# Two-layer trunk with gated convolution and several attentions over two token groups

A Trainium2 kernel in Tile, and a series of changes to it. Each change is traced through the code, then its result is given.

The kernel runs two layers over a 1024-token group "p" and a 512-token group "s": a normed input projection, attention and convolution branches, and an output projection added to the residual. The projections use a high and a low part of each operand in three TensorE matmuls that accumulate in PSUM, while ScalarE and VectorE evacuate PSUM and, with GpSimd, split and normalise. Intermediate stacks, gates and hidden states go through DRAM tiles held in `S`. Apart from those of the `const` pool, SBUF and PSUM tiles come from tagged rings whose sizes stand in `BUF_TABLE`, and tiles of one tag are first written in code order. Queued work in `BG` (norm steps, rope tables) and `TAIL` (stack transposes) is traced mostly inside the matmul groups through `mid`, and `ahead` drains `BG` before it loads the next operand.

## The inputs

The reference program's inputs, by name, type and shape:

~~~text
x_prompt: float32 [1, 1024, 1024]
x_sample: float32 [1, 512, 1024]
mem_prompt: float32 [1, 256, 1024]
mem_sample: float32 [1, 256, 1024]
norm_g: float32 [2, 1024]
w_in: float32 [2, 1024, 3840]
w_out: float32 [2, 1280, 1024]
mem_norm_g: float32 [2, 1024]
w_mem_kv: float32 [2, 1024, 512]
mem_qk_g: float32 [2, 2, 64]
conv_w: float32 [1, 3, 512]
swa_qk_g: float32 [1, 2, 64]
swa_sink: float32 [1, 8]
ax_qk_g: float32 [1, 2, 64]
diff_qk_g: float32 [1, 2, 64]
diff_lambda: float32 [1, 4, 64]
diff_subln_g: float32 [1, 128]
~~~

## The kernel

This version passes the check below. Parts that the changes do not touch are left out, as marked.

~~~python
import math
from contextlib import ExitStack
import concourse.bass as bass
import concourse.tile as tile
from concourse import mybir
from concourse._compat import with_exitstack
from concourse.masks import make_identity
F32 = mybir.dt.float32
F32R = mybir.dt.float32r
ACTF = mybir.ActivationFunctionType
ALU = mybir.AluOpType
AXL = mybir.AxisListType
PSUM = bass.MemoryType.PSUM
DRAM = bass.MemoryType.DRAM
D = 1024
KT = D // 128
HD = 64
WINDOW = 128
GRID_W = 64
EPS = 1e-6
NEG = -1e30
TMAX = 1024
GROUPS = {"p": 1024, "s": 512}
L0_CHUNKS = (
    [("kv", 0), ("q", 0), ("z", 4), ("q", 1), ("z", 6), ("mq", 0), ("z", 8)]
    + [x for c in range(4) for x in (("gch", c), ("gbz", c))]
)
L1_CHUNKS = [
    ("kv", 0), ("q", 0), ("z", 0), ("q", 1), ("z", 2),
    ("dk", 0), ("dq", 0), ("dv", 0), ("z", 4), ("dk", 1), ("dq", 1), ("dv", 1), ("z", 6),
    ("mq", 0), ("z", 8),
]
CHUNKS = [L0_CHUNKS, L1_CHUNKS]
BUF_TABLE = {
    "act": 16, "whi": 6, "wlo": 6, "wraw": 3, "xh": 3, "grow": 1, "stk": 4, "bw": 6, "tb": 2, "sm": 12, "nm": 8, "sx": 6, "su": 12, "sk": 4, "s4": 2,
    "e": 4, "pthi": 3, "ptlo": 3, "k": 3, "v": 2, "qhh": 2, "qll": 2, "aw": 3,
    "s": 3, "t": 2, "d": 2, "o": 1,
}
TABS = ["swa_q", "swa_k", "ax_q", "ax_k", "diff_q", "diff_k"]
def in_order(tc, chains):
    first = {}
    for n, ins in enumerate(tc.nc.cur_bb.bb.instructions):
        for o in ins.outs:
            t = getattr(o, "bass_ap", None)
            nm = t.tensor.name if t is not None else None
            if nm is not None and nm not in first:
                first[nm] = n, ins
    for tiles in chains.values():
        prev = None
        for _, ins in sorted((first[t.tensor.name] for t in tiles), key=lambda x: x[0]):
            if prev is not None and prev is not ins:
                tc.add_manual_dep(
# ... lines 53 to 58 left out
def trunk_kernel(ctx: ExitStack, tc: tile.TileContext, a: dict, dbg=None):
    nc = tc.nc
    const = ctx.enter_context(tc.tile_pool(name="const", bufs=1))
    sb = ctx.enter_context(tc.tile_pool(name="sb", bufs=1))
    dr = ctx.enter_context(tc.tile_pool(name="dr", bufs=1, space=DRAM))
    psum = ctx.enter_context(tc.tile_pool(name="psum", bufs=1, space=PSUM))
    BUFS = dict(BUF_TABLE)
    chains = {}
    def ring(pool, shape, dt, tag, nm, stream=""):
        t = pool.tile(shape, dt, tag=tag, name=nm, bufs=BUFS[tag])
        chains.setdefault((tag, stream), []).append(t)
        return t
    def bw(nm):
        return ring(sb, [128, 512], F32, "bw", nm)
    def aw(nm):
        return ring(sb, [128, 512], F32, "aw", nm)
    def et(nm):
        return ring(sb, [128, 1024], F32, "e", nm)
    def small(n, nm):
        return sb.tile([128, n], F32, tag="sm", name=nm, bufs=BUFS["sm"])
    def smalla(n, nm):
        return ring(sb, [128, n], F32, nm, nm)
    def tabt(n, nm):
        return ring(sb, [128, 256], F32, "tb", nm)[:, 0:n]
    def f32(ap):
        return ap.bitcast(F32)
    def dma(out, in_):
        nc.sync.dma_start(
            out=f32(out) if out.dtype == F32R else out, in_=f32(in_) if in_.dtype == F32R else in_
        )
    ident_r = const.tile([128, 128], F32R, name="ident_r")
    ident = f32(ident_r)
    ident0 = ring(sb, [128, 256], F32, "tb", "ident0")[:, 0:128]
    make_identity(nc, ident0)
    nc.vector.tensor_copy(out=ident_r, in_=ident0)
    mhalf = const.tile([128, 16], F32, name="mhalf")
    nc.vector.memset(mhalf, -0.5)
    ones = const.tile([128, 2], F32, name="ones")
    nc.vector.memset(ones, 1.0)
    wmask = const.tile([128, 2, 128], F32, name="wmask")
    nc.sync.dma_start(out=wmask, in_=a["wmask"].rearrange("s p j -> p s j"))
    nsink = const.tile([128, 8], F32, name="nsink")
    nc.sync.dma_start(out=nsink, in_=a["swa_sink"][0].partition_broadcast(128))
    nc.vector.tensor_scalar(out=nsink, in0=nsink, scalar1=-1.0, scalar2=None, op0=ALU.mult)
    convw = const.tile([128, 4, 3], F32, name="convw")
    nc.sync.dma_start(out=convw, in_=a["conv_w"])
    mg = const.tile([128, 2, 2, HD], F32, name="mg")
    nc.sync.dma_start(out=mg, in_=a["mem_qk_g"].partition_broadcast(128))
    gsub = const.tile([128, 1], F32, name="gsub")
    nc.sync.dma_start(out=gsub, in_=a["diff_subln_g"].rearrange("o p -> p o"))
    lam_init = 0.8 - 0.6 * math.exp(-0.3 * 1)
    nc.vector.tensor_scalar(out=gsub, in0=gsub, scalar1=0.5 * (1.0 - lam_init), scalar2=None, op0=ALU.mult)
    lamb = const.tile([128, 1], F32, name="lamb")
    lv = tabt(4 * HD, "lv").rearrange("p (k d) -> p k d", k=4)
    nc.sync.dma_start(out=lv, in_=a["diff_lambda"][0].partition_broadcast(128))
    lpr = tabt(2 * HD, "lpr").rearrange("p (a d) -> p a d", a=2)
    nc.vector.tensor_tensor(out=lpr, in0=lv[:, 0:4:2, :], in1=lv[:, 1:4:2, :], op=ALU.mult)
    ls = small(2, "ls")
    nc.vector.tensor_reduce(out=ls, in_=lpr, axis=AXL.X, op=ALU.add)
    nc.scalar.activation(out=ls, in_=ls, func=ACTF.Exp)
    nc.vector.tensor_tensor(out=lamb, in0=ls[:, 0:1], in1=ls[:, 1:2], op=ALU.subtract)
    nc.vector.tensor_scalar(out=lamb, in0=lamb, scalar1=lam_init, scalar2=None, op0=ALU.add)
    tab = {}
    def rope_table(nm):
        i = TABS.index(nm)
        g2 = tabt(2 * HD, "g2").rearrange("p (a d) -> p a d", a=2)
        nc.sync.dma_start(out=g2, in_=a["rope_g"][i].partition_broadcast(128))
        cs = ring(sb, [128, 1024], F32, "xh", "cs").rearrange("p (t a d) -> p t a d", t=8, a=2)
        nc.sync.dma_start(out=cs, in_=a["rope"][1 if nm.startswith("ax") else 0])
        nc.gpsimd.tensor_tensor(
            out=cs, in0=cs, in1=g2.unsqueeze(1).to_broadcast([128, 8, 2, HD]), op=ALU.mult
        )
        tab[nm] = dr.tile([128, 8, 2, HD], F32, name=f"tab_{nm}")
        nc.sync.dma_start(out=tab[nm], in_=cs)
    S = {}
    for g, T in GROUPS.items():
        for l in range(2):
            hq = {0: [("q", 0), ("q", 1), ("mq", 0)], 1: [("q", 0), ("q", 1), ("dq", 0), ("dq", 1), ("dk", 0), ("dk", 1), ("mq", 0)]}[l]
            for k in hq:
                S[g, l, *k] = dr.tile([128, 4, T], F32R, name=f"st_{g}{l}{k[0]}{k[1]}")
            S[g, l, "k", 0] = dr.tile([128, 2, T], F32R, name=f"st_{g}{l}k")
            S[g, l, "v", 0] = dr.tile([128, 2, T // 128, 128], F32R, name=f"v_{g}{l}")
            S[g, l, "mk", 0] = dr.tile([128, 4, 256], F32R, name=f"mk_{g}{l}")
            S[g, l, "mv", 0] = dr.tile([128, 4, 2, 128], F32R, name=f"mv_{g}{l}")
            if l:
                for i in range(2):
                    S[g, l, "dv", i] = dr.tile([128, 2, T // 128, 256], F32R, name=f"dv_{g}{l}{i}")
            S[g, l, "zg"] = dr.tile([128, 10, T], F32, name=f"zg_{g}{l}")
            S[g, l, "y"] = dr.tile([128, 10, T], F32, name=f"y_{g}{l}")
        S[g, "x1"] = dr.tile([T, D], F32, name=f"x1_{g}")
        for l in range(2):
            S[g, l, "h"] = dr.tile([128, KT, T], F32, name=f"h_{g}{l}")
    S["m", 1, "h"] = dr.tile([128, KT, 512], F32, name="h_m1")
    def split(out_hi, out_lo, src, lo_eng):
        nc.scalar.copy(out=out_hi, in_=src)
        lo_eng.tensor_tensor(out=out_lo, in0=src, in1=f32(out_hi), op=ALU.subtract)
    def first(f):
        def g(*args, **kw):
            with tc.high_priority():
                return f(*args, **kw)
        return g
    @first
    def load_w(src, n_pairs):
        hi, lo = [], []
        for kp in range(n_pairs):
            lo_ = ring(sb, [128, 2, 256], F32R, "wlo", "wlo")
            h = ring(sb, [128, 2, 256], F32R, "whi", "whi")
            raw = ring(sb, [128, 2, 256], F32, "wraw", "wraw")
            dma(out=raw, in_=src[kp].rearrange("p (k n) -> p k n", k=2))
            split(h, lo_, raw, nc.gpsimd if kp % 2 else nc.vector)
            hi.append(h)
            lo.append(lo_)
        return hi, lo
    def rstd(out, ss, mul, add):
        n = ss.free_size()
        nc.vector.tensor_scalar(out=ss, in0=ss, scalar1=mul, scalar2=add, op0=ALU.mult, op1=ALU.add)
        e = mhalf[:, 0:n]
        if len(ss.shape) == 3:
            e = e.rearrange("p (a b) -> p a b", a=ss.shape[1])
        nc.gpsimd.tensor_tensor(out=out, in0=ss, in1=e, op=ALU.pow)
    BG = []
    def bg(n=1):
        for _ in range(n):
            if BG:
                with tc.high_priority():
                    BG.pop(0)()
    def norm_steps(rows, grow, put, banks="d"):
        hh = {}
        def vec(t):
            x = ring(sb, [128, 1024], F32, "xh", "x")
            dma(out=x, in_=rows[t])
            h = hh[t] = ring(sb, [128, 1024], F32, "xh", "h")
            ss = small(1, "ss")
            nc.scalar.activation(out=h, in_=x, func=ACTF.Square, accum_out=ss)
            rs = small(1, "rs")
            rstd(rs, ss, 1.0 / D, EPS)
            nc.vector.scalar_tensor_tensor(out=h, in0=x, scalar=rs, in1=grow(), op0=ALU.mult, op1=ALU.mult)
        def tr(t, q):
            ps = ring(psum, [128, 4, 128], F32, banks, "hT")
            for k in range(4):
                kk = 4 * q + k
                nc.tensor.transpose(ps[:, k, :], hh[t][:, kk * 128:(kk + 1) * 128], ident)
            put(t, q, ps)
        v = [lambda t=t: vec(t) for t in range(4)]
        x = [lambda t=t, q=q: tr(t, q) for t in range(4) for q in range(2)]
        return [v[0], v[1], x[0], x[1], v[2], x[2], x[3], v[3], x[4], x[5], x[6], x[7]]
    def new_h():
        return [[None, None] for _ in range(4)]
    def put_act(hs):
        def put(t, q, ps):
            for i in range(2):
                if t == 0:
                    hs[2 * q + i][:] = [ring(sb, [128, 2, 512], F32R, "act", f"h{j}") for j in range(2)]
                hi, lo = hs[2 * q + i]
                sl = slice(t * 128, (t + 1) * 128)
                nc.scalar.copy(out=hi[:, :, sl], in_=ps[:, 2 * i:2 * i + 2, :])
                nc.vector.tensor_tensor(
                    out=lo[:, :, sl], in0=ps[:, 2 * i:2 * i + 2, :], in1=f32(hi[:, :, sl]), op=ALU.subtract
                )
        return put
    def put_dram(dst, tok0):
        def put(t, q, ps):
            ht = bw("ht").rearrange("p (k t) -> p k t", k=4)
            nc.scalar.copy(out=ht, in_=ps)
            dma(out=dst[:, 4 * q:4 * q + 4, tok0 + t * 128:tok0 + (t + 1) * 128], in_=ht)
        return put
    @first
    def load_act(src, n):
        out = []
        for kp in range(n):
            lo = ring(sb, [128, 2, 512], F32R, "act", "alo")
            hi = ring(sb, [128, 2, 512], F32R, "act", "ahi")
            dma(out=lo, in_=src[:, 2 * kp:2 * kp + 2, :])
            for i in range(2):
                split(hi[:, i, :], lo[:, i, :], f32(lo[:, i, :]), nc.gpsimd if i else nc.vector)
            out.append((hi, lo))
        return out
    def mm_a(out, hs, sl, w, mid=None):
        whi, wlo = w
        n = 2 * len(hs)
        for k in range(n):
            hi, lo = hs[k // 2]
            h, l_ = hi[:, k % 2, sl], lo[:, k % 2, sl]
            wh, wl = whi[k // 2][:, k % 2, :], wlo[k // 2][:, k % 2, :]
            nc.tensor.matmul(out=out, lhsT=h, rhs=wh, start=(k == 0), stop=False)
            nc.tensor.matmul(out=out, lhsT=h, rhs=wl, start=False, stop=False)
            nc.tensor.matmul(out=out, lhsT=l_, rhs=wh, start=False, stop=(k == n - 1))
            if mid and k == n // 2 - 1:
                mid()
    def mm_b(out, hs, w, csl, mid=None):
        whi, wlo = w
        n = 2 * len(hs)
        for k in range(n):
            hi, lo = hs[k // 2]
            h, l_ = hi[:, k % 2, :], lo[:, k % 2, :]
            wh, wl = whi[k // 2][:, k % 2, csl], wlo[k // 2][:, k % 2, csl]
            nc.tensor.matmul(out=out, lhsT=wh, rhs=h, start=(k == 0), stop=False)
            nc.tensor.matmul(out=out, lhsT=wh, rhs=l_, start=False, stop=False)
            nc.tensor.matmul(out=out, lhsT=wl, rhs=h, start=False, stop=(k == n - 1))
            if mid and k == n // 2 - 1:
                mid()
    TAIL = []
    def flush(n=0):
        while len(TAIL) > n:
            with tc.high_priority():
                TAIL.pop(0)()
    def between(keep=2):
        if len(TAIL) > keep:
            flush(len(TAIL) - 1)
        else:
            bg()
    def store_stack(t, nh, dst, h0, tok):
        for hp in range(nh // 2):
            st = ring(sb, [128, 2, 2, 128], F32R, "stk", "stk")
            src = t[:, :, 2 * hp:2 * hp + 2, :]
            nc.scalar.copy(out=st[:, :, :, 0:HD], in_=src)
            nc.gpsimd.tensor_tensor(out=st[:, :, :, HD:128], in0=src, in1=f32(st[:, :, :, 0:HD]), op=ALU.subtract)
            def tail(st=st, hp=hp):
                ps = ring(psum, [128, 2, 2, 128], F32R, "d", "stT")
                for h in range(2):
                    for tt in range(2):
                        nc.tensor.transpose(ps[:, h, tt, :], st[:, tt, h, :], ident_r)
                ev = bw("stev").bitcast(F32R).rearrange("p (h t) -> p h t", h=2)
                nc.vector.tensor_copy(out=ev, in_=f32(ps).rearrange("p h t d -> p h (t d)"))
                dma(out=dst[:, h0 + 2 * hp:h0 + 2 * hp + 2, tok:tok + 256], in_=ev)
            TAIL.append(tail)
    @first
    def prep(ps, nh, dst, h0, tok, table=None, gain=None, rq=None):
        raw = bw("raw")[:, 0:2 * nh * HD].rearrange("p (t h d) -> p t h d", t=2, h=nh)
        nc.scalar.copy(out=raw, in_=ps)
        sq = bw("sq")[:, 0:2 * nh * HD].rearrange("p (t h d) -> p t h d", t=2, h=nh)
        nc.scalar.activation(out=sq, in_=raw, func=ACTF.Square)
        ss = small(2 * nh, "ss").rearrange("p (t h) -> p t h", t=2)
        nc.vector.tensor_reduce(out=ss, in_=sq, axis=AXL.X, op=ALU.add)
        if rq is not None:
            t0 = tok // 128
            rstd(rq[:, h0:h0 + nh, t0:t0 + 2].rearrange("p h t -> p t h"), ss, 1.0, HD * EPS)
        else:
            rs = small(2 * nh, "rs").rearrange("p (t h) -> p t h", t=2)
            rstd(rs, ss, 1.0 / HD, EPS)
            nc.vector.tensor_tensor(
                out=raw, in0=raw, in1=rs.unsqueeze(3).to_broadcast([128, 2, nh, HD]), op=ALU.mult
            )
        if gain is not None:
            nc.gpsimd.tensor_tensor(
                out=raw, in0=raw,
                in1=gain.unsqueeze(1).unsqueeze(1).to_broadcast([128, 2, nh, HD]), op=ALU.mult,
            )
            store_stack(raw, nh, dst, h0, tok)
            return
        t0 = tok // 128
        tb = tabt(4 * HD, "tb").rearrange("p (t a d) -> p t a d", t=2, a=2)
        dma(out=tb, in_=tab[table][:, t0:t0 + 2])
        t2 = sq
        for i in range(2):
            o, n = slice(32 * i, 32 * i + 32), slice(32 - 32 * i, 64 - 32 * i)
            nc.gpsimd.tensor_tensor(
                out=t2[:, :, :, o], in0=raw[:, :, :, n],
                in1=tb[:, :, 1, o].unsqueeze(2).to_broadcast([128, 2, nh, 32]), op=ALU.mult,
            )
        nc.gpsimd.tensor_tensor(
            out=raw, in0=raw, in1=tb[:, :, 0, :].unsqueeze(2).to_broadcast([128, 2, nh, HD]), op=ALU.mult
        )
# ... lines 322 to 324 left out
    def put_v(ps, nh, d, dst, t0):
        for h in range(nh):
            vt = ring(sb, [128, 512], F32R, "stk", "vt")[:, 0:4 * d].rearrange("p (t e) -> p t e", t=2)
            hi = vt[:, :, 0:d]
            nc.scalar.copy(out=hi, in_=ps[:, :, h, :])
            nc.vector.tensor_tensor(out=vt[:, :, d:2 * d], in0=ps[:, :, h, :], in1=f32(hi), op=ALU.subtract)
            dma(out=dst[:, h, t0:t0 + 2, :], in_=vt)
    @first
    def silu2(ps, nm):
        th = bw(nm)
        nc.scalar.activation(out=th, in_=ps, func=ACTF.Tanh, scale=0.5)
        nc.vector.scalar_tensor_tensor(out=th, in0=th, scalar=1.0, in1=ps, op0=ALU.add, op1=ALU.mult)
        return th
    def load_g(src):
        box = []
        def get():
            if not box:
                grow = ring(sb, [128, D], F32, "grow", "grow")
                dma(out=grow, in_=src.partition_broadcast(128))
                box.append(grow)
            return box[0]
        return get
    RQ = {}
    def rows_of(src, hf=0):
        return [src[(4 * hf + t) * 128:(4 * hf + t + 1) * 128, :] for t in range(4)]
    def load_h(g, l):
        return [load_act(S[g, l, "h"][:, :, hf * 512:(hf + 1) * 512], 4) for hf in range(GROUPS[g] // 512)]
    def in_proj(g, l, hs, ids, ahead=None):
        T = GROUPS[g]
        nt = T // 128
        for ci in ids:
# ... lines 356 to 359 left out
            if kind in ("z", "gch", "gbz"):
# ... lines 361 to 365 left out
                for hf in range(T // 512):
# ... lines 367 to 382 left out
                    else:
                        z1 = silu2(p1, "z1")
                        if kind == "gbz":
                            yc = bw("yc")
                            nc.gpsimd.tensor_tensor(out=yc, in0=z1, in1=cv, op=ALU.mult)
                            dma(out=S[g, l, "y"][:, i, tsl], in_=yc)
                        else:
                            dma(out=S[g, l, "zg"][:, i + 1, tsl], in_=z1)
                flush()
                continue
            for tp in range(nt // 2):
                ps = ring(psum, [128, 2, 256], F32, "d", "pa")
                for t in range(2):
                    tt = 2 * tp + t
                    start = (g, l, ci) == ("p", 0, 0) and tp < 2
                    mm_a(
                        ps[:, t, :], hs[tt // 4], slice((tt % 4) * 128, (tt % 4 + 1) * 128), w,
                        (lambda: (flush(2), bg(3))) if start else between,
                    )
                tok = tp * 256
                if kind in ("q", "dq", "dk", "mq"):
                    p4 = ps.rearrange("p t (h d) -> p t h d", d=HD)
                    key = (g, l, kind)
                    if kind != "dk" and key not in RQ:
                        nh = 4 if kind == "mq" else 8
                        RQ[key] = const.tile([128, nh, nt], F32, name=f"rq_{g}{l}{kind}")
                    base = {"q": "swa" if l == 0 else "ax", "dq": "diff", "dk": "diff", "mq": ""}[kind]
                    if kind == "mq":
                        prep(p4, 4, S[g, l, "mq", 0], 0, tok, gain=mg[:, l, 0, :], rq=RQ[key])
                    elif kind == "dk":
                        prep(p4, 4, S[g, l, "dk", i], 0, tok, table="diff_k")
                    else:
                        prep(p4, 4, S[g, l, kind, i], 0, tok, table=base + "_q", rq=RQ[key][:, 4 * i:4 * i + 4, :])
                elif kind == "kv":
                    put_v(ps[:, :, 128:256].rearrange("p t (h d) -> p t h d", d=HD), 2, HD, S[g, l, "v", 0], 2 * tp)
                    prep(
                        ps[:, :, 0:128].rearrange("p t (h d) -> p t h d", d=HD), 2, S[g, l, "k", 0], 0, tok,
                        table=("swa" if l == 0 else "ax") + "_k",
                    )
                elif kind == "dv":
                    put_v(ps.rearrange("p t (h d) -> p t h d", d=128), 2, 128, S[g, l, "dv", i], 2 * tp)
    INNER, CONV = {}, {}
    def conv_cols(g, c, inner):
        n = len(inner)
        out = []
        for hf in range(n):
            x = inner[hf]
            cv = bw("cv")
            nc.gpsimd.tensor_scalar(
                out=cv, in0=x, scalar1=convw[:, c, 1:2], scalar2=0.5, op0=ALU.mult, op1=ALU.mult
            )
            wl, wr = CW[:, c, 0:1], CW[:, c, 2:3]
            nc.vector.scalar_tensor_tensor(
                out=cv[:, 1:512], in0=x[:, 0:511], scalar=wl, in1=cv[:, 1:512], op0=ALU.mult, op1=ALU.add)
            nc.vector.scalar_tensor_tensor(
                out=cv[:, 0:511], in0=x[:, 1:512], scalar=wr, in1=cv[:, 0:511], op0=ALU.mult, op1=ALU.add)
            if hf > 0:
                nc.vector.scalar_tensor_tensor(
                    out=cv[:, 0:1], in0=inner[hf - 1][:, 511:512], scalar=wl, in1=cv[:, 0:1],
                    op0=ALU.mult, op1=ALU.add)
            if hf < n - 1:
                nc.vector.scalar_tensor_tensor(
                    out=cv[:, 511:512], in0=inner[hf + 1][:, 0:1], scalar=wr, in1=cv[:, 511:512],
                    op0=ALU.mult, op1=ALU.add)
            out.append(cv)
        CONV[g] = out
    CW = const.tile([128, 4, 3], F32, name="convw_half")
    nc.vector.tensor_scalar(out=CW, in0=convw, scalar1=0.5, scalar2=None, op0=ALU.mult)
    def mem_rows():
        return [a[f"mem_{g}"][t * 128:(t + 1) * 128, :] for g in "ps" for t in range(2)]
    def mem_kv(l, hs, ahead=None):
        for ci in range(2):
            if ahead and ci:
                ahead()
            w = load_w(a["w_mem_kv"][l, ci], 4)
            for gi, g in enumerate("ps"):
                ps = ring(psum, [128, 2, 256], F32, "d", "pm")
                for t in range(2):
                    tt = 2 * gi + t
                    mm_a(
                        ps[:, t, :], hs, slice(tt * 128, (tt + 1) * 128), w,
                        between if l else lambda: (flush(2), bg(2)),
                    )
                p4 = ps.rearrange("p t (h d) -> p t h d", d=HD)
                if ci == 0:
                    prep(p4, 4, S[g, l, "mk", 0], 0, 0, gain=mg[:, l, 1, :])
                else:
                    put_v(p4, 4, HD, S[g, l, "mv", 0], 0)
    def load_q(src, shape):
        out = []
        for i, nm in enumerate(("qhh", "qll")):
            t = ring(sb, shape, F32R, nm, nm)
            for r in range(2):
                dma(out=t[64 * r:64 * r + 64], in_=src(slice(64 * i, 64 * i + 64)))
            out.append(t)
        return out
    def scores(out, q2, k):
        nc.tensor.matmul(out=out, lhsT=q2[0], rhs=k, start=True, stop=False)
        nc.tensor.matmul(out=out, lhsT=q2[1], rhs=k, start=False, stop=True)
    def pt_split(ps):
        n = ps.free_size()
        hi = ring(sb, [128, 512], F32R, "pthi", "pthi")[:, 0:n]
        lo = ring(sb, [128, 512], F32R, "ptlo", "ptlo")[:, 0:n]
        nc.scalar.copy(out=hi, in_=ps)
        nc.vector.tensor_tensor(out=lo, in0=ps, in1=f32(hi), op=ALU.subtract)
        return hi, lo
    def fold(o, nm):
        n = o.free_size()
        t = aw(nm)[0:64, 0:n]
        nc.scalar.copy(out=t, in_=o[64:128])
        return t
    def finish_gqa(g, l, o, c0, tok):
        zg = aw("zg")[:, 0:256].rearrange("p (c t) -> p c t", c=2)
        dma(out=zg, in_=S[g, l, "zg"][:, c0:c0 + 2, tok:tok + 128])
        t = fold(o.rearrange("p h t -> p (h t)"), "of").rearrange("p (h t) -> p h t", h=4)
        y = aw("yo")[:, 0:256].rearrange("p (c t) -> p c t", c=2)
        for r in range(2):
            nc.vector.tensor_tensor(
                out=y[64 * r:64 * r + 64], in0=o[0:64, r:4:2, :], in1=t[:, r:4:2, :], op=ALU.add
            )
        nc.gpsimd.tensor_tensor(out=y, in0=y, in1=zg, op=ALU.mult)
        dma(out=S[g, l, "y"][:, c0:c0 + 2, tok:tok + 128], in_=y)
    def load_kv(g, l, j):
        T = GROUPS[g]
        k = ring(sb, [128, 1024], F32R, "k", "k")[:, 0:T]
        dma(out=k, in_=S[g, l, "k", 0][:, j, :])
        v = ring(sb, [128, 8, 256], F32R, "v", "v")[:, 0:T // 128, 0:128]
        dma(out=v, in_=S[g, l, "v", 0][:, j])
        return k, v
    def swa(g, j):
        T = GROUPS[g]
# ... lines 514 to 516 left out
        for qt in range(nt):
# ... lines 518 to 521 left out
            W = nb * 128
# ... lines 523 to 567 left out
            finish_gqa(g, 0, o.rearrange("p (h t) -> p h t", h=4), 4 + 2 * j, tok)
    def softmax(parts, sc, e, su):
        n, np_ = parts[0].shape[1], len(parts)
        nm = smalla(n * np_, "nm")
# ... lines 572 to 587 left out
        nc.vector.reciprocal(out=su, in_=su)
    def head_softmax(q2, k, T, sc, su, e):
        parts, es = [], []
        for n0 in range(0, T, 512):
            s = ring(psum, [128, 1, 512], F32, "s", "s")
            scores(s[:, 0, :], q2, k[:, n0:n0 + 512])
            parts.append(s)
            es.append(e[:, n0:n0 + 512].unsqueeze(1))
        softmax(parts, sc, es, su)
    def ax(g, j):
        T = GROUPS[g]
# ... lines 599 to 635 left out
    def diff(g, hd, half=None):
        T = GROUPS[g]
# ... lines 638 to 715 left out
    def mem_attn(g, l, half=None):
        T = GROUPS[g]
        rq = RQ[g, l, "mq"]
        for c in range(2):
            ks, vs = [], []
            k2 = ring(sb, [128, 1024], F32R, "k", "k")[:, 0:512].rearrange("p (h t) -> p h t", h=2)
            dma(out=k2, in_=S[g, l, "mk", 0][:, 2 * c:2 * c + 2, :])
            v2 = ring(sb, [128, 8, 256], F32R, "v", "v")[:, 0:4, 0:128].rearrange("p (h t) d -> p h t d", h=2)
            dma(out=v2, in_=S[g, l, "mv", 0][:, 2 * c:2 * c + 2])
            for qb in range(T // 512) if half is None else (half,):
                tok = qb * 512
                zg = aw("zg")
                dma(out=zg, in_=S[g, l, "zg"][:, 8 + c, tok:tok + 512])
                y = aw("yo")
                for i in range(2):
                    h = 2 * c + i
                    q2 = load_q(lambda r: S[g, l, "mq", 0][r, h, tok:tok + 512], [128, 512])
                    e = et("e").rearrange("p (t k) -> p t k", t=4)
                    su = smalla(4, "su")
                    for t2 in range(0, 4, 2):
                        s = ring(psum, [128, 2, 256], F32, "s", "s")
                        for t in range(2):
                            scores(s[:, t, :], [x[:, (t2 + t) * 128:(t2 + t + 1) * 128] for x in q2], k2[:, i, :])
                        qt = 4 * qb + t2
                        softmax([s], rq[:, h, qt:qt + 2], [e[:, t2:t2 + 2, :]], su[:, t2:t2 + 2])
                    nc.vector.tensor_scalar(out=su, in0=su, scalar1=0.5, scalar2=None, op0=ALU.mult)
                    nc.vector.tensor_tensor(
                        out=e, in0=e, in1=su.unsqueeze(2).to_broadcast([128, 4, 256]), op=ALU.mult
                    )
                    o = ring(psum, [128, 512], F32, "o", "o")
                    for b in range(2):
                        ps = ring(psum, [128, 512], F32, "t", "pT", "A")
                        for t in range(4):
                            nc.tensor.transpose(ps[:, t * 128:(t + 1) * 128], e[:, t, b * 128:(b + 1) * 128], ident)
                        for n, x in enumerate(pt_split(ps)):
                            nc.tensor.matmul(
                                out=o, lhsT=v2[:, i, b, :], rhs=x, start=(b == 0 and n == 0), stop=(b == 1 and n == 1)
                            )
                    t = fold(o, "of")
                    nc.vector.tensor_tensor(out=y[64 * i:64 * i + 64], in0=o[0:64], in1=t, op=ALU.add)
                nc.gpsimd.tensor_tensor(out=y, in0=y, in1=zg, op=ALU.mult)
                dma(out=S[g, l, "y"][:, 8 + c, tok:tok + 512], in_=y)
    def load_y(g, l, hf):
        return load_act(S[g, l, "y"][:, :, hf * 512:(hf + 1) * 512], 5)
    def out_proj(g, l, hf, ys, ahead=None):
        T = GROUPS[g]
        src = a[f"x_{g}"] if l == 0 else S[g, "x1"]
        dst = S[g, "x1"] if l == 0 else a[f"out_{g}"]
        for ci in range(4):
            if ahead and ci == 3:
                ahead()
            w = load_w(a["w_out"][l, ci], 5)
            for tp in range(2):
                ps = ring(psum, [128, 2, 256], F32, "d", "po")
                for t in range(2):
                    tt = 2 * tp + t
                    mm_a(ps[:, t, :], ys, slice(tt * 128, (tt + 1) * 128), w, lambda: between(0))
                rows = slice(hf * 512 + tp * 256, hf * 512 + (tp + 1) * 256)
                cols = slice(ci * 256, (ci + 1) * 256)
                xr = bw("xr").rearrange("p (t n) -> p t n", t=2)
                dma(out=xr, in_=src[rows, cols].rearrange("(t p) n -> p t n", p=128))
                nc.vector.tensor_tensor(out=xr, in0=ps, in1=xr, op=ALU.add)
                dma(out=dst[rows, cols].rearrange("(t p) n -> p t n", p=128), in_=xr)
    def layer(g, l, hs, ahead=None):
        if l == 0:
            in_proj(g, l, hs, range(0, 3))
            swa(g, 0)
            in_proj(g, l, hs, range(3, 5))
            swa(g, 1)
            in_proj(g, l, hs, range(5, 7))
            mem_attn(g, l)
            in_proj(g, l, hs, range(7, 15), ahead)
        else:
            in_proj(g, l, hs, range(0, 3))
            ax(g, 0)
            in_proj(g, l, hs, range(3, 5))
            ax(g, 1)
            in_proj(g, l, hs, range(5, 9))
            diff(g, 0)
            diff(g, 1)
            in_proj(g, l, hs, range(9, 15), ahead)
            for half in range(GROUPS[g] // 512):
                diff(g, 2, half)
                diff(g, 3, half)
                mem_attn(g, l, half)
    nxt = {}
    def ahead(key, load):
        def f():
            bg(len(BG))
            nxt[key] = load()
        return f
    hm, hp = new_h(), [new_h(), new_h()]
    g0, gm0, gm1, g1 = (load_g(a[n][l]) for n, l in (("norm_g", 0), ("mem_norm_g", 0), ("mem_norm_g", 1), ("norm_g", 1)))
    BG.extend(norm_steps(mem_rows(), gm0, put_act(hm), "s"))
    bg(12)
    rope_table("swa_k")
    rope_table("swa_q")
    BG.extend(norm_steps(rows_of(a["x_p"]), g0, put_act(hp[0]), "s"))
    mem_kv(0, hm)
    bg(12)
    BG.extend(norm_steps(rows_of(a["x_p"], 1), g0, put_act(hp[1]), "s"))
    BG.extend(norm_steps(rows_of(a["x_s"]), g0, put_dram(S["s", 0, "h"], 0)))
    BG.extend(norm_steps(mem_rows(), gm1, put_dram(S["m", 1, "h"], 0)))
    BG.extend([lambda n=n: rope_table(n) for n in TABS[2:]])
    layer("p", 0, hp, ahead("hs", lambda: load_h("s", 0)))
    layer("s", 0, nxt["hs"], ahead("m", lambda: load_act(S["m", 1, "h"], 4)))
    mem_kv(1, nxt["m"], ahead("y0", lambda: load_y("p", 0, 0)))
    out_proj("p", 0, 0, nxt["y0"], ahead("y1", lambda: load_y("p", 0, 1)))
    BG.extend(norm_steps(rows_of(S["p", "x1"]), g1, put_dram(S["p", 1, "h"], 0)))
    out_proj("p", 0, 1, nxt["y1"], ahead("ys", lambda: load_y("s", 0, 0)))
    BG.extend(norm_steps(rows_of(S["p", "x1"], 1), g1, put_dram(S["p", 1, "h"], 512)))
    out_proj("s", 0, 0, nxt["ys"], ahead("hp", lambda: load_h("p", 1)))
    BG.extend(norm_steps(rows_of(S["s", "x1"]), g1, put_dram(S["s", 1, "h"], 0)))
    layer("p", 1, nxt["hp"], ahead("hs", lambda: load_h("s", 1)))
    layer("s", 1, nxt["hs"])
    out_proj("p", 1, 0, load_y("p", 1, 0), ahead("y1", lambda: load_y("p", 1, 1)))
    out_proj("p", 1, 1, nxt["y1"], ahead("ys", lambda: load_y("s", 1, 0)))
    out_proj("s", 1, 0, nxt["ys"])
    in_order(tc, chains)
    if dbg:
        for nm, key in dbg.items():
            dma(out=a[nm], in_=S[key].bitcast(F32))
def host_arrays(inputs):
    import numpy as np
    f = {k: np.asarray(v) for k, v in inputs.items()}
    axp = np.concatenate([np.arange(0, 16), np.arange(32, 48), np.arange(16, 32), np.arange(48, 64)])
    swap = np.concatenate([np.arange(32, 64), np.arange(0, 32)])
    def heads(base, n, perm=None):
        perm = np.arange(64) if perm is None else perm
        return np.concatenate([base + 64 * h + perm for h in range(n)])
    def cols(l, kind, i):
        r = np.arange
        if l == 0:
            off = {"q": 1536, "k": 2048, "v": 2176, "mq": 2304, "z": 2560}
        else:
            off = {"q": 0, "k": 512, "v": 640, "dq": 768, "dk": 1280, "dv": 1792, "mq": 2304, "z": 2560}
        perm = axp if l else None
        if kind == "q":
            return heads(off["q"] + 256 * i, 4, perm)
# ... lines 855 to 863 left out
    def pieces(w, idx):
        k = w.shape[0]
        return w[:, idx].reshape(k // 256, 2, 128, 256).transpose(0, 2, 1, 3).reshape(k // 256, 128, 512)
# ... lines 867 to 874 left out
    out["w_mem_kv"] = np.stack(
        [np.stack([pieces(f["w_mem_kv"][l], np.arange(256 * c, 256 * c + 256)) for c in range(2)]) for l in range(2)])
    out["conv_w"] = f["conv_w"][0].reshape(3, 4, 128).transpose(2, 1, 0)
    for n in ("norm_g", "mem_norm_g", "mem_qk_g", "swa_sink", "diff_lambda", "diff_subln_g"):
        out[n] = f[n]
    gains = []
# ... lines 881 to 888 left out
    def angles(p, dim):
        inv = np.float32(10000.0) ** (-np.arange(0, dim, 2, dtype=np.float32) / np.float32(dim))
        return p.astype(np.float32)[:, None] * inv.astype(np.float32)[None, :]
# ... lines 892 to 902 left out
_OUTS = [("out_p", (1024, D)), ("out_s", (512, D))]
def build(arrays, dbg=None, dbg_shapes=None):
# ... lines 905 to 907 left out
    for n, v in arrays.items():
        a[n] = nc.dram_tensor(f"in_{n}_dram", v.shape, mybir.dt.from_np(v.dtype), kind="ExternalInput").ap()
    for i, (n, shape) in enumerate(_OUTS):
        a[n] = nc.dram_tensor(f"out_{i}_dram", shape, F32, kind="ExternalOutput").ap()
    for n, shape in (dbg_shapes or {}).items():
        a[n] = nc.dram_tensor(n, shape, F32, kind="ExternalOutput").ap()
# ... lines 914 to 916 left out
def kernel(**inputs):
    from concourse.bass_utils import run_bass_kernel_spmd as _run
    arrays = host_arrays(inputs)
    nc = build(arrays)
    r = _run(nc, [{f"in_{n}_dram": v for n, v in arrays.items()}], core_ids=[0])
    got = [r.results[0][f"out_{i}_dram"] for i in range(len(_OUTS))]
    return tuple(x.reshape((1,) + x.shape) for x in got)
~~~

## The check

Each version is built for the chip and then run in the instruction-level simulator with its race detector on. The run must end, and the outputs must be finite and agree with the reference within bounds. A version can fail by a data race (a PSUM bank conflict among them), a semaphore race, a deadlock, NaN or inf, wrong values, a read of memory that it has not written, or a refusal by the build. The simulator fills memory that was never written with NaN and refuses most reads of bytes that still belong to an earlier tile. Tile gives a tile its slot at its first write; tiles of one tag take their slots in the order in which the code first writes them, while other ready work may be reordered; a deadlock over slots is found when the kernel is built.

## Change 1, to the kernel above

~~~diff
--- before.py
+++ after.py
@@ -96,28 +96,31 @@
     ones = const.tile([128, 2], F32, name="ones")
     nc.vector.memset(ones, 1.0)
     wmask = const.tile([128, 2, 128], F32, name="wmask")
-    nc.sync.dma_start(out=wmask, in_=a["wmask"].rearrange("s p j -> p s j"))
     nsink = const.tile([128, 8], F32, name="nsink")
-    nc.sync.dma_start(out=nsink, in_=a["swa_sink"][0].partition_broadcast(128))
-    nc.vector.tensor_scalar(out=nsink, in0=nsink, scalar1=-1.0, scalar2=None, op0=ALU.mult)
     convw = const.tile([128, 4, 3], F32, name="convw")
-    nc.sync.dma_start(out=convw, in_=a["conv_w"])
     mg = const.tile([128, 2, 2, HD], F32, name="mg")
-    nc.sync.dma_start(out=mg, in_=a["mem_qk_g"].partition_broadcast(128))
     gsub = const.tile([128, 1], F32, name="gsub")
-    nc.sync.dma_start(out=gsub, in_=a["diff_subln_g"].rearrange("o p -> p o"))
+    lamb = const.tile([128, 1], F32, name="lamb")
     lam_init = 0.8 - 0.6 * math.exp(-0.3 * 1)
-    nc.vector.tensor_scalar(out=gsub, in0=gsub, scalar1=0.5 * (1.0 - lam_init), scalar2=None, op0=ALU.mult)
-    lamb = const.tile([128, 1], F32, name="lamb")
-    lv = tabt(4 * HD, "lv").rearrange("p (k d) -> p k d", k=4)
-    nc.sync.dma_start(out=lv, in_=a["diff_lambda"][0].partition_broadcast(128))
-    lpr = tabt(2 * HD, "lpr").rearrange("p (a d) -> p a d", a=2)
-    nc.vector.tensor_tensor(out=lpr, in0=lv[:, 0:4:2, :], in1=lv[:, 1:4:2, :], op=ALU.mult)
-    ls = small(2, "ls")
-    nc.vector.tensor_reduce(out=ls, in_=lpr, axis=AXL.X, op=ALU.add)
-    nc.scalar.activation(out=ls, in_=ls, func=ACTF.Exp)
-    nc.vector.tensor_tensor(out=lamb, in0=ls[:, 0:1], in1=ls[:, 1:2], op=ALU.subtract)
-    nc.vector.tensor_scalar(out=lamb, in0=lamb, scalar1=lam_init, scalar2=None, op0=ALU.add)
+    CW = const.tile([128, 4, 3], F32, name="convw_half")
+    def load_constants():
+        nc.sync.dma_start(out=wmask, in_=a["wmask"].rearrange("s p j -> p s j"))
+        nc.sync.dma_start(out=nsink, in_=a["swa_sink"][0].partition_broadcast(128))
+        nc.vector.tensor_scalar(out=nsink, in0=nsink, scalar1=-1.0, scalar2=None, op0=ALU.mult)
+        nc.sync.dma_start(out=convw, in_=a["conv_w"])
+        nc.sync.dma_start(out=mg, in_=a["mem_qk_g"].partition_broadcast(128))
+        nc.sync.dma_start(out=gsub, in_=a["diff_subln_g"].rearrange("o p -> p o"))
+        nc.vector.tensor_scalar(out=gsub, in0=gsub, scalar1=0.5 * (1.0 - lam_init), scalar2=None, op0=ALU.mult)
+        lv = tabt(4 * HD, "lv").rearrange("p (k d) -> p k d", k=4)
+        nc.sync.dma_start(out=lv, in_=a["diff_lambda"][0].partition_broadcast(128))
+        lpr = tabt(2 * HD, "lpr").rearrange("p (a d) -> p a d", a=2)
+        nc.vector.tensor_tensor(out=lpr, in0=lv[:, 0:4:2, :], in1=lv[:, 1:4:2, :], op=ALU.mult)
+        ls = small(2, "ls")
+        nc.vector.tensor_reduce(out=ls, in_=lpr, axis=AXL.X, op=ALU.add)
+        nc.scalar.activation(out=ls, in_=ls, func=ACTF.Exp)
+        nc.vector.tensor_tensor(out=lamb, in0=ls[:, 0:1], in1=ls[:, 1:2], op=ALU.subtract)
+        nc.vector.tensor_scalar(out=lamb, in0=lamb, scalar1=lam_init, scalar2=None, op0=ALU.add)
+        nc.vector.tensor_scalar(out=CW, in0=convw, scalar1=0.5, scalar2=None, op0=ALU.mult)
     tab = {}
     def rope_table(nm):
         i = TABS.index(nm)
@@ -230,7 +233,7 @@
             hi = ring(sb, [128, 2, 512], F32R, "act", "ahi")
             dma(out=lo, in_=src[:, 2 * kp:2 * kp + 2, :])
             for i in range(2):
-                split(hi[:, i, :], lo[:, i, :], f32(lo[:, i, :]), nc.gpsimd if i else nc.vector)
+                split(hi[:, i, :], lo[:, i, :], f32(lo[:, i, :]), nc.vector)
             out.append((hi, lo))
         return out
     def mm_a(out, hs, sl, w, mid=None):
@@ -243,7 +246,7 @@
             nc.tensor.matmul(out=out, lhsT=h, rhs=wh, start=(k == 0), stop=False)
             nc.tensor.matmul(out=out, lhsT=h, rhs=wl, start=False, stop=False)
             nc.tensor.matmul(out=out, lhsT=l_, rhs=wh, start=False, stop=(k == n - 1))
-            if mid and k == n // 2 - 1:
+            if mid and k == n // 4:
                 mid()
     def mm_b(out, hs, w, csl, mid=None):
         whi, wlo = w
@@ -255,7 +258,7 @@
             nc.tensor.matmul(out=out, lhsT=wh, rhs=h, start=(k == 0), stop=False)
             nc.tensor.matmul(out=out, lhsT=wh, rhs=l_, start=False, stop=False)
             nc.tensor.matmul(out=out, lhsT=wl, rhs=h, start=False, stop=(k == n - 1))
-            if mid and k == n // 2 - 1:
+            if mid and k == n // 4:
                 mid()
     TAIL = []
     def flush(n=0):
@@ -446,8 +449,6 @@
                     op0=ALU.mult, op1=ALU.add)
             out.append(cv)
         CONV[g] = out
-    CW = const.tile([128, 4, 3], F32, name="convw_half")
-    nc.vector.tensor_scalar(out=CW, in0=convw, scalar1=0.5, scalar2=None, op0=ALU.mult)
     def mem_rows():
         return [a[f"mem_{g}"][t * 128:(t + 1) * 128, :] for g in "ps" for t in range(2)]
     def mem_kv(l, hs, ahead=None):
@@ -798,7 +799,7 @@
                 diff(g, 2, half)
                 diff(g, 3, half)
                 mem_attn(g, l, half)
-    nxt = {}
+    nxt, wait = {}, [lambda: None]
     def ahead(key, load):
         def f():
             bg(len(BG))
@@ -808,6 +809,7 @@
     g0, gm0, gm1, g1 = (load_g(a[n][l]) for n, l in (("norm_g", 0), ("mem_norm_g", 0), ("mem_norm_g", 1), ("norm_g", 1)))
     BG.extend(norm_steps(mem_rows(), gm0, put_act(hm), "s"))
     bg(12)
+    load_constants()
     rope_table("swa_k")
     rope_table("swa_q")
     BG.extend(norm_steps(rows_of(a["x_p"]), g0, put_act(hp[0]), "s"))
@@ -821,11 +823,11 @@
     layer("s", 0, nxt["hs"], ahead("m", lambda: load_act(S["m", 1, "h"], 4)))
     mem_kv(1, nxt["m"], ahead("y0", lambda: load_y("p", 0, 0)))
     out_proj("p", 0, 0, nxt["y0"], ahead("y1", lambda: load_y("p", 0, 1)))
-    BG.extend(norm_steps(rows_of(S["p", "x1"]), g1, put_dram(S["p", 1, "h"], 0)))
+    BG.extend(wait + norm_steps(rows_of(S["p", "x1"]), g1, put_dram(S["p", 1, "h"], 0)))
     out_proj("p", 0, 1, nxt["y1"], ahead("ys", lambda: load_y("s", 0, 0)))
-    BG.extend(norm_steps(rows_of(S["p", "x1"], 1), g1, put_dram(S["p", 1, "h"], 512)))
+    BG.extend(wait + norm_steps(rows_of(S["p", "x1"], 1), g1, put_dram(S["p", 1, "h"], 512)))
     out_proj("s", 0, 0, nxt["ys"], ahead("hp", lambda: load_h("p", 1)))
-    BG.extend(norm_steps(rows_of(S["s", "x1"]), g1, put_dram(S["s", 1, "h"], 0)))
+    BG.extend(6 * wait + norm_steps(rows_of(S["s", "x1"]), g1, put_dram(S["s", 1, "h"], 0)))
     layer("p", 1, nxt["hp"], ahead("hs", lambda: load_h("s", 1)))
     layer("s", 1, nxt["hs"])
     out_proj("p", 1, 0, load_y("p", 1, 0), ahead("y1", lambda: load_y("p", 1, 1)))
~~~

The change moves the constant loads and the `CW` computation into `load_constants()`, called after the first norm steps, gives every `load_act` subtraction to VectorE, moves the `mid` call to `k == n // 4`, and prepends empty steps to three `BG` lists. Two things are to be checked: whether every constant is written before its first reader, and whether the `BG` steps finish before `load_h` reads their output.

`bg(12)` runs the `mem_rows()` steps, which read `ident`, `mhalf` and `grow`; `make_identity`, the `ident_r` copy and the `mhalf` memset stay at the top. `load_constants()` follows. `mg` is first read by `prep(..., gain=mg[:, l, 1, :])` in `mem_kv(0, hm)`, and `conv_cols`, `swa` and `diff` run only under `layer`, later still. Inside, the `convw` DMA precedes the `CW` product. Each constant has its writer traced first.

The three layer-1 lists become 13, 13 and 18 steps; an empty step emits nothing. `f` runs `bg(len(BG))`, which pops every step, and only then `load()`. Both "p" lists are queued before `out_proj("s", 0, 0, ...)` loads `S["p", 1, "h"]` at `ci == 3`, and the "s" list before `layer("p", 1, ...)`. The loads depend on the `put_dram` writes.

`n // 4` is 2 for `n` of 8 and 10, so `mid` still runs once per group. Three "xh" slots let every norm step get its `x` and `h` from slots that earlier-traced work frees, so a step traced later closes no circle there. The Trainium skill's PSUM page says a group's first matmul clears the written bits, not the data, of one whole 2 KiB bank; `ps` fills a bank, and `hT` and `stT` occupy others.

Verdict: it passes the check.

Result: the version passed the check.

## Change 2, to the kernel above

~~~diff
--- before.py
+++ after.py
@@ -32,7 +32,7 @@
 ]
 CHUNKS = [L0_CHUNKS, L1_CHUNKS]
 BUF_TABLE = {
-    "act": 16, "whi": 6, "wlo": 6, "wraw": 3, "xh": 3, "grow": 1, "stk": 4, "bw": 6, "tb": 2, "sm": 12, "nm": 8, "sx": 6, "su": 12, "sk": 4, "s4": 2,
+    "act": 16, "whi": 7, "wlo": 7, "wraw": 3, "xh": 2, "grow": 1, "stk": 4, "bw": 6, "tb": 2, "sm": 12, "nm": 8, "sx": 6, "su": 12, "sk": 4, "s4": 2,
     "e": 4, "pthi": 3, "ptlo": 3, "k": 3, "v": 2, "qhh": 2, "qll": 2, "aw": 3,
     "s": 3, "t": 2, "d": 2, "o": 1,
 }
~~~

The change raises the "whi" and "wlo" rings from six to seven buffers each and lowers the "xh" ring from three to two. Two things are to be checked: whether the `x`, `h` and `cs` tiles can each get one of two "xh" slots without a circular wait, and whether all the pools together still fit in SBUF.

`vec(t)` puts `x` and `h` in "xh"; `h` is freed only after `tr(t, 0)` and `tr(t, 1)`. The order is `v[0], v[1], x[0], x[1]`, so with two slots `v[1]`'s `h` waits while `v[0]`'s `h` and `v[1]`'s own `x` hold both.

For the list over `a["x_s"]`, `between()` pops `v[0]` and `v[1]` in chunk `("kv", 0)` at `tp` 2 and 3, and `x[0]` in `("q", 0)` at `tp` 0. Each `prep` there queues two tails, so the mids from `tp` 1 on only flush, and `x[1]` falls after the chunk. Its `hT` is a "d" tile, first written after the `stT` of the tail queued by "kv" `tp` 3, which is flushed at "q" `tp` 1. That `stT` needs its `prep`, whose `ss` is an "sm" tile first written after `v[1]`'s `ss`. The Square activation of `v[1]` writes its `ss` together with the waiting `h`. The circle closes, and no slot comes free.

SBUF is not exceeded: "whi" and "wlo" gain 2 KiB each, and "xh" loses 4 KiB.

Verdict: it deadlocks.

Result: the version deadlocked.

~~~text
DeadlockException: Deadlock detected!
Tile grow_4948 (needed by I-4949, InstDMACopy from kernel.py::86) is waiting for a slot of tag 'grow' (without tag= or offset=, a tile's tag is its name) of pool 'sb' (bufs=1); all of that tag's slots are held by grow_333.
Tile h_1172 (needed by I-1174, InstActivation from kernel.py::192) is waiting for a slot of tag 'xh' of pool 'sb' (bufs=2); all of that tag's slots are held by h_1079, x_1170.
Tile whi_1602 (needed by I-1605, InstTensorCopy from kernel.py::153) is waiting for a slot of tag 'whi' (without tag= or offset=, a tile's tag is its name) of pool 'sb' (bufs=7); all of that tag's slots are held by whi_1219, whi_1225, whi_1231, whi_1237, whi_1584, whi_1590, whi_1596.
[cut]
~~~

## Change 3, on top of change 1

~~~diff
--- before.py
+++ after.py
@@ -32,7 +32,7 @@
 ]
 CHUNKS = [L0_CHUNKS, L1_CHUNKS]
 BUF_TABLE = {
-    "act": 16, "whi": 6, "wlo": 6, "wraw": 3, "xh": 3, "grow": 1, "stk": 4, "bw": 6, "tb": 2, "sm": 12, "nm": 8, "sx": 6, "su": 12, "sk": 4, "s4": 2,
+    "act": 16, "whi": 6, "wlo": 6, "wraw": 3, "xh": 3, "grow": 1, "stk": 4, "ht": 1, "bw": 6, "tb": 2, "sm": 12, "nm": 8, "sx": 6, "su": 12, "sk": 4, "s4": 2,
     "e": 4, "pthi": 3, "ptlo": 3, "k": 3, "v": 2, "qhh": 2, "qll": 2, "aw": 3,
     "s": 3, "t": 2, "d": 2, "o": 1,
 }
@@ -221,7 +221,7 @@
         return put
     def put_dram(dst, tok0):
         def put(t, q, ps):
-            ht = bw("ht").rearrange("p (k t) -> p k t", k=4)
+            ht = ring(sb, [128, 512], F32, "stk", "ht").rearrange("p (k t) -> p k t", k=4)
             nc.scalar.copy(out=ht, in_=ps)
             dma(out=dst[:, 4 * q:4 * q + 4, tok0 + t * 128:tok0 + (t + 1) * 128], in_=ht)
         return put
~~~

The change adds an "ht" entry of one buffer to `BUF_TABLE` and takes the `ht` tile of `put_dram` from the "stk" ring instead of "bw". Two things are to be checked: whether the four "stk" slots serve `ht`, `vt` and the tiles queued in `TAIL` without a circular wait, and whether the "ht" entry leaves the SBUF allocation and every `BUFS[tag]` lookup valid.

The "stk" tag has four slots. A stack tile stays until its tail's transposes, while `vt` and `ht` go with a DMA traced directly after their last write. `between()` calls `bg()` only when `len(TAIL)` is at most 2, so two slots never depend on a tail that comes after `ht`. `f` drains without flushing. In `layer("p", 0, ...)` it acts among `gch` and `gbz` chunks, after `("z", 8)` has flushed and with no `prep` running; in `out_proj`, `between(0)` has emptied `TAIL` before `ci == 3`. In `layer("p", 1, ...)` the chunks kv, q0, q1, dk0 and dv0 give 7, 1, 4, 4 and 6 `bg()` calls, 22 in all, so the 18 queued steps are used up before chunk 9. No circle can form.

`ring` passes `tag=tag` and reads `BUFS[tag]`. For `ht` the tag is "stk" and "ht" is only the name, so the new entry is never looked up and no tile creates a slot for it. The tile is 512 floats, 2 KiB, the size of `stk` and `vt`, so the "stk" slots do not grow, and the other tags keep their counts.

Verdict: it passes the check.

Result: the version passed the check.
